# A change to a kernel

A Trainium2 kernel in Tile for eight cores. Each change is traced through the code before it is run; then its result is given, and at the end why.

## The reference

~~~python
import math
import jax, jax.numpy as jnp
from jax import lax
import numpy as np
D_MODEL = 2048
BATCH = 1
SEQ = 256
DEPTH = 1
CHUNK = 64
D_MIX = D_MODEL
HEAD_DIM = 128
D_A = D_MIX // 2
D_B = D_MIX - D_A
H_A = D_A // HEAD_DIM
H_B = D_B // HEAD_DIM
LEFT_CHUNKS = 8
BAND = (LEFT_CHUNKS + 1) * CHUNK
MAX_REL = 128
IDX_H = 16
IDX_D = 64
TOPK_MAX = 256
Q_BLOCK = 128
EPS = 1e-6
SPLIT_SIZES = [D_A, D_A, D_A, D_A, D_B, D_B, D_B, D_B, IDX_H * IDX_D, IDX_D, IDX_H]
D_IN = sum(SPLIT_SIZES)
kernel_name = "hybrid_chunked_relpos_dsa_block"
def rms_norm(x, g):
    xf = x.astype(jnp.float32)
    y = xf * lax.rsqrt(jnp.mean(xf * xf, axis=-1, keepdims=True) + EPS)
    return (y * g.astype(jnp.float32)).astype(x.dtype)
def alibi_slopes(n_heads):
    return jnp.asarray([2.0 ** (-8.0 * (h + 1) / n_heads) for h in range(n_heads)], dtype=jnp.float32)
def chunked_relpos_attention(q, k, v, rel_bias):
    B, T, H, Dh = q.shape
    nc = T // CHUNK
    pad = LEFT_CHUNKS * CHUNK
    qc = q.reshape(B, nc, CHUNK, H, Dh)
    kp = jnp.pad(k, ((0, 0), (pad, 0), (0, 0), (0, 0)))
    vp = jnp.pad(v, ((0, 0), (pad, 0), (0, 0), (0, 0)))
    band = jnp.arange(nc)[:, None] * CHUNK + jnp.arange(BAND)[None, :]
    kb = kp[:, band]
    vb = vp[:, band]
    key_pos = band - pad
    q_pos = jnp.arange(T).reshape(nc, CHUNK)
    valid = key_pos >= 0
    rel = jnp.clip(q_pos[:, :, None] - key_pos[:, None, :], -MAX_REL, MAX_REL) + MAX_REL
    bias = rel_bias.astype(jnp.float32)[:, rel]
    s = jnp.einsum('bcqhd,bckhd->bhcqk', qc, kb).astype(jnp.float32) * (Dh ** -0.5) + bias[None]
    s = jnp.where(valid[None, None, :, None, :], s, -jnp.inf)
    p = jax.nn.softmax(s, axis=-1).astype(v.dtype)
    o = jnp.einsum('bhcqk,bckhd->bcqhd', p, vb)
    return o.reshape(B, T, H, Dh)
def dsa_sparse_attention(q, k, v, q_idx, k_idx, w_idx, slopes):
    B, T, H, Dh = q.shape
    top = min(TOPK_MAX, T // 4)
    nb = T // Q_BLOCK
    key_chunk = jnp.arange(T) // CHUNK
    idx_scale = (IDX_H ** -0.5) * (IDX_D ** -0.5)
    gather = jax.vmap(lambda arr, ii: arr[ii])
    def block(i):
        start = i * Q_BLOCK
        qb = lax.dynamic_slice_in_dim(q, start, Q_BLOCK, axis=1)
        qib = lax.dynamic_slice_in_dim(q_idx, start, Q_BLOCK, axis=1)
        wib = lax.dynamic_slice_in_dim(w_idx, start, Q_BLOCK, axis=1)
        q_pos = start + jnp.arange(Q_BLOCK)
        logits = jnp.einsum('bqhd,bsd->bqhs', qib, k_idx).astype(jnp.float32)
        score = jnp.einsum('bqh,bqhs->bqs', wib.astype(jnp.float32) * idx_scale, jax.nn.relu(logits))
        admissible = key_chunk[None, :] <= (q_pos // CHUNK)[:, None]
        score = jnp.where(admissible[None], score, -jnp.inf)
        sel_score, sel = lax.top_k(score, top)
        sel_valid = jnp.isfinite(sel_score)
        kg = gather(k, sel)
        vg = gather(v, sel)
        s = jnp.einsum('bqhd,bqjhd->bhqj', qb, kg).astype(jnp.float32) * (Dh ** -0.5)
        dist = jnp.abs(q_pos[None, :, None] - sel).astype(jnp.float32)
        s = s - slopes[None, :, None, None] * dist[:, None]
        s = jnp.where(sel_valid[:, None], s, -jnp.inf)
        p = jax.nn.softmax(s, axis=-1).astype(v.dtype)
        return jnp.einsum('bhqj,bqjhd->bqhd', p, vg)
    out = lax.map(block, jnp.arange(nb))
    return jnp.transpose(out, (1, 0, 2, 3, 4)).reshape(B, T, H, Dh)
def setup_float32(seed: int = 0) -> dict:
    key = jax.random.key(0)
    kx, kg, kin, krb, kout, kf = jax.random.split(key, 6)
    x = jax.random.normal(kx, (BATCH, SEQ, D_MODEL), jnp.float32)
    norm_gain = 1.0 + 0.01 * jax.random.normal(kg, (DEPTH, D_MODEL), jnp.float32)
    w_in = jax.random.normal(kin, (DEPTH, D_MODEL, D_IN), jnp.float32) * (D_MODEL ** -0.5)
    rel_bias = 0.5 * jax.random.normal(krb, (DEPTH, H_A, 2 * MAX_REL + 1), jnp.float32)
    w_out = jax.random.normal(kout, (DEPTH, D_MIX, D_MODEL), jnp.float32) * (D_MIX ** -0.5)
    final_gain = 1.0 + 0.01 * jax.random.normal(kf, (D_MODEL,), jnp.float32)
    return {"x": x, "norm_gain": norm_gain, "w_in": w_in, "rel_bias": rel_bias,
            "w_out": w_out, "final_gain": final_gain}
def reference_float32(x, norm_gain, w_in, rel_bias, w_out, final_gain):
    B, T, _ = x.shape
    offsets = [int(o) for o in np.cumsum(SPLIT_SIZES)[:-1]]
    slopes = alibi_slopes(H_B)
    for l in range(DEPTH):
        h = rms_norm(x, norm_gain[l])
        proj = jnp.einsum('btd,de->bte', h, w_in[l])
        qa, ka, va, ga, qb, kb, vb, gb, qi, ki, wi = jnp.split(proj, offsets, axis=-1)
        heads = lambda t, n: t.reshape(B, T, n, HEAD_DIM)
        out_a = chunked_relpos_attention(heads(qa, H_A), heads(ka, H_A), heads(va, H_A), rel_bias[l])
        out_b = dsa_sparse_attention(heads(qb, H_B), heads(kb, H_B), heads(vb, H_B),
                                     qi.reshape(B, T, IDX_H, IDX_D), ki, wi, slopes)
        ya = out_a.reshape(B, T, D_A) * jax.nn.silu(ga)
        yb = out_b.reshape(B, T, D_B) * jax.nn.silu(gb)
        y = jnp.concatenate([ya, yb], axis=-1)
        x = x + jnp.einsum('bte,ed->btd', y, w_out[l])
    return rms_norm(x, final_gain)
_drawn_inputs = setup_float32
def setup_float32(seed=0):
    import zlib
    import numpy as np
    out = dict(_drawn_inputs(seed))
    spreads = {}
    factors = {}
    for name, (base, spread) in spreads.items():
        noise = np.random.default_rng([zlib.crc32(name.encode()), seed]).standard_normal(out[name].shape)
        drawn = base * np.exp(spread * noise) if base else spread * noise
        out[name] = __import__('jax').numpy.asarray(drawn.astype(out[name].dtype))
    for name, factor in factors.items():
        out[name] = (out[name] * factor).astype(out[name].dtype)
    return out
def setup_inputs():
    return {k: jnp.asarray(v).astype(jnp.bfloat16) for k, v in setup_float32(0).items()}
def reference(**inputs):
    out = reference_float32(**{k: v.astype(jnp.float32) for k, v in inputs.items()})
    return jax.tree.map(lambda v: v.astype(jnp.bfloat16), out)
~~~

## The kernel

This version passes the check below.

~~~python
import numpy as np
import ml_dtypes
import concourse.bass as bass
from concourse import mybir
BF = mybir.dt.bfloat16
F16 = mybir.dt.float16
F32 = mybir.dt.float32
ALU = mybir.AluOpType
ACT = mybir.ActivationFunctionType
AX = mybir.AxisListType
NEG = -1.0e30
D = 2048
EPS = 1e-6
def input_shard_spec():
    eight = ("core_a", "core_b", "hbm")
    return {"w_out": (None, None, eight), "final_gain": (eight,)}
def _tables():
    bf = ml_dtypes.bfloat16
    tab = np.zeros((8, 128, 40), np.float32)
    chunk = np.zeros((8, 24, 256), np.float32)
    alibi = np.zeros((8, 2, 384), np.float32)
    for r in range(8):
        is_b, j = r // 4, r % 4
        for i in range(2):
            slope = 2.0 ** (-8.0 * (2 * j + i + 1) / 8)
            alibi[r, i] = -slope * np.abs(np.arange(384) - 127)
        for c in range(3):
            chunk[r, c * 8:c * 8 + 8] = np.where(np.arange(256) // 64 <= c + 1, 0.0, NEG)
        for p in range(128):
            h = p % 16
            tab[r, p, h] = 1.0
            tab[r, p, 16 + h % 2 * 8 + h // 2] = 1.0
            tab[r, p, 32 + p % 8] = 1.0
    return tab.astype(bf), chunk.astype(bf), alibi.astype(bf)
def kernel(tc, ins, outs):
    nc = tc.nc
    with tc.manual_schedule():
        _body(tc, nc, ins, outs)
def _body(tc, nc, ins, outs):
    x, w_in, w_out = ins["x"][0], ins["w_in"][0], ins["w_out"][0]
    ng, rb, fg, out = ins["norm_gain"][0], ins["rel_bias"][0], ins["final_gain"], outs[0][0]
    tab_np, chunk_np, alibi_np = _tables()
    tab_d = nc.inline_tensor(tab_np)
    chunk_d = nc.inline_tensor(chunk_np)
    alibi_d = nc.inline_tensor(alibi_np)
    posvec = nc.dram_tensor("posvec", [2, 2, 384], BF)
    with tc.sbuf_pool(name="sb", bufs=1) as sb, tc.psum_pool(name="ps", bufs=1) as ps:
        def bank(i, shape=(128, 512), dt=F32):
            return ps.tile(list(shape), dt, name=f"bank{i}")
        zeros = sb.tile([128, 256], BF, name="zeros")
        nc.vector.memset(zeros[:], 0.0)
        eps = sb.tile([128, 1], F32, name="eps")
        nc.vector.memset(eps[:], EPS)
        identt = sb.tile([128, 128], BF, name="identt")
        nc.gpsimd.memset(identt[:], 0.0)
        nc.gpsimd.affine_select(out=identt[:], in_=identt[:], compare_op=ALU.not_equal, fill=1.0, base=0, pattern=[[-1, 128]], channel_multiplier=1)
        pe = nc.tensor.partition_id()
        pe_b, pe_j = nc.tensor.snap(pe // 4), nc.tensor.snap(pe % 4)
        chain = []
        def after(h, name):
            tc.add_manual_dep(h.ins, name, mybir.DependencyInfo(mybir.DependencyClass.Sync, mybir.DependencyReason.DATA), reason="pace the loads")
        def load(dst, src, depth=None):
            h = nc.sync.dma_start(out=dst, in_=src)
            if depth and len(chain) >= depth:
                after(h, chain[-depth].ins.name)
            chain.append(h)
            return h
        xs = sb.tile([128, 2, 2, 1024], BF, name="xs")
        grow = sb.tile([32, 128], BF, name="grow")
        nc.vector.memset(grow[:], 0.0)
        nc.scalar.dma_start(out=grow[0:16], in_=ng.rearrange("(m p) -> m p", m=16))
        gcol = sb.tile([128, 32], BF, name="gcol")
        for lh in range(2):
            for t in range(2):
                eng = nc.scalar if lh else nc.sync
                eng.dma_start(out=xs[:, t, lh], in_=x[t * 128:(t + 1) * 128, lh * 1024:(lh + 1) * 1024])
        dummy = sb.tile([128, 2], F32, name="dummy")
        nc.scalar.activation(dummy[:], zeros[:, 0:2], ACT.Sqrt)
        ident = identt[:]
        sp = nc.sync.partition_id()
        sp_b, sp_j = nc.sync.snap(sp // 4), nc.sync.snap(sp % 4)
        gp = nc.gpsimd.partition_id()
        gp_j = nc.gpsimd.snap(gp % 4)
        rbj = rb[bass.ds(gp_j * 2, 2), :]
        nc.gpsimd.dma_start(out=posvec[0, :, 0:256], in_=rbj[:, 1:257])
        nc.gpsimd.dma_start(out=posvec[0, :, 256:384], in_=rbj[:, 256:257].broadcast_to([2, 128]))
        nc.gpsimd.dma_start(out=posvec[1], in_=alibi_d[bass.ds(gp, 1)].rearrange("o h n -> (o h) n"))
        warm = bank(6)
        NW = 7
        for i in range(NW):
            nc.tensor.matmul(warm[:, 0:256], zeros[:, 0:128], zeros[:], start=(i == 0), stop=(i == NW - 1))
        wv = w_in.rearrange("(h k p) c -> h p k c", h=2, p=128)
        wki = sb.tile([128, 2, 80], BF, name="wki")
        wqi = sb.tile([128, 8, 256], BF, name="wqi")
        tab = sb.tile([128, 40], BF, name="tab")
        chunk = sb.tile([24, 256], BF, name="chunk")
        ksel = sb.tile([128, 4, 128], BF, name="ksel")
        nc.vector.memset(ksel[:], 0.0)
        wq = sb.tile([128, 2, 8, 256], BF, name="wq")
        def load_piece(ws, s, pc, depth=4):
            lh, q4 = pc // 2, pc % 2
            return load(ws[:, lh, q4 * 4:q4 * 4 + 4], wv[lh, :, q4 * 4:q4 * 4 + 4, bass.ds(sp_b * 4096 + sp_j * 256 + s * 1024, 256)], depth=depth)
        def load_two(ws, s, k, depth=4):
            lh, k = k // 8, k % 8
            return load(ws[:, lh, k:k + 2], wv[lh, :, k:k + 2, bass.ds(sp_b * 4096 + sp_j * 256 + s * 1024, 256)], depth=depth)
        def load_wqi(k):
            load(wqi[:, k:k + 2], wv[bass.ds(sp_b, 1), :, k:k + 2, bass.ds(sp_j * 256 + 8192, 256)].rearrange("h p k c -> p (h k) c"))
        load_two(wq, 0, 0)
        load_two(wq, 0, 2, None)
        load_two(wq, 0, 4, None)
        load_wqi(0)
        load_wqi(2)
        load(wki[:], wv[bass.ds(sp_b, 1), :, bass.ds(sp_j * 2, 2), 9216:9296].rearrange("h p k c -> p (h k) c"))
        load_wqi(4)
        load_wqi(6)
        tab_in = nc.gpsimd.dma_start(out=tab[:], in_=tab_d[bass.ds(gp, 1)].rearrange("o p c -> (o p) c"))
        after(tab_in, chain[0].ins.name)
        nc.gpsimd.dma_start(out=chunk[:], in_=chunk_d[bass.ds(gp, 1)].rearrange("o p c -> (o p) c"))
        r16, hsel, d8 = tab[:, 0:16], tab[:, 16:32], tab[:, 32:40]
        def load_section(s, name):
            ws = sb.tile([128, 2, 8, 256], BF, name=name)
            for pc in range(4):
                load_piece(ws, s, pc)
            return ws
        load_two(wq, 0, 6, None)
        load_two(wq, 0, 8, None)
        load_two(wq, 0, 10, None)
        wq2 = load_two(wq, 0, 12, None)
        wq3 = load_two(wq, 0, 14, None)
        wk = load_section(1, "wk")
        bias = sb.tile([128, 2, 256], BF, name="bias")
        toep = bass.AP(tensor=posvec, offset=0, ap=[[768, 2], [1, 128], [384, 2], [1, 256]])
        nc.sync.dma_start(out=bias[:], in_=toep[bass.ds(sp_b, 1)].rearrange("o p h q -> (o p) h q"))
        wg = load_section(3, "wg")
        wvv = load_section(2, "wvv")
        xres = sb.tile([128, 2, 256], BF, name="xres")
        load(xres[:], x[:, bass.ds(sp * 256, 256)].rearrange("(t p) c -> p t c", p=128), depth=4)
        fgb = sb.tile([128, 256], BF, name="fgb")
        load(fgb[:], fg.rearrange("(o c) -> o c", o=1).broadcast_to([128, 256]), depth=4)
        wo = sb.tile([128, 16, 256], BF, name="wo")
        wov = w_out.rearrange("(k p) c -> p k c", p=128)
        late_wo = []
        for i in range(4):
            late_wo.append(load(wo[:, i * 4:i * 4 + 4], wov[:, i * 4:i * 4 + 4], depth=4))
        qx = sb.tile([128, 8, 2, 3, 8], F16, name="qx")
        qx_all = sb.tile([128, 8, 2, 3, 8], F16, name="qx_all")
        kx = sb.tile([64, 256], F16, name="kx")
        kx_all = sb.tile([128, 4, 256], F16, name="kx_all")
        mask_mine = sb.tile([24, 256], BF, name="mask_mine")
        masks = [sb.tile([128, 2, 256], BF, name=f"mask{t}") for t in range(2)]
        y_mine = [sb.tile([128, 2, 128], BF, name=f"y{t}") for t in range(2)]
        y_all = [[sb.tile([128, 8, 128], BF, name=f"yall{t}{h}") for h in range(2)] for t in range(2)]
        z_mine = [sb.tile([128, 128], F32, name=f"z{t}") for t in range(2)]
        pieces = [[(0, 168), (168, 256)], [(0, 128), (128, 192), (192, 256)]]
        z_all = [sb.tile([128, 8, 128], F32, name=f"zall{t}") for t in range(2)]
        ss_mine = [sb.tile([128, 2 + t], F32, name=f"ss{t}") for t in range(2)]
        ss_all = [sb.tile([128, 8, 2 + t], F32, name=f"ssall{t}") for t in range(2)]
        kiT = sb.tile([128, 256], F16, name="kiT")
        qiT = sb.tile([128, 3, 128], F16, name="qiT")
        wi = sb.tile([80, 8, 24], F16, name="wi")
        wi_all = sb.tile([128, 24], F16, name="wi_all")
        selw = sb.tile([128, 3 * 136], F16, name="selw")
        hexp = sb.tile([128, 128], F16, name="hexp")
        nc.vector.memset(qiT[:], 0.0)
        for t in range(2):
            nc.vector.memset(masks[t][:, 0], 0.0)
        nc.vector.memset(masks[0][0:64, 1], 0.0)
        dve_b = nc.vector.snap(nc.vector.partition_id() // 4)
        nc.vector.memset(selw[:], 0.0)
        shared = [qx_all[:], kx_all[:], wi_all[:]] + [m[:, 1] for m in masks] + [y[:] for ys in y_all for y in ys] + [z[:] for z in z_all + ss_all]
        with tc.collective(replica_groups=[list(range(8))], shared_outs=shared, sems=16) as cc:
            hT = sb.tile([128, 2, 8, 256], F16, name="hT")
            gf = sb.tile([128, 2, 8], F32, name="gf")
            ssq = sb.tile([128, 2, 2], F32, name="ssq")
            junk = sb.tile([128, 1024], BF, name="junk")
            junk2 = sb.tile([128, 1024], BF, name="junk2")
            ND = 5
            def square_act(t, lh):
                nc.scalar.activation(junk[:], xs[:, t, lh], ACT.Square, accum_out=ssq[:, t, lh:lh + 1])
            def square_dve(t, lh, n0=0, n1=1024, i=None):
                i = lh if i is None else i
                nc.vector.scalar_tensor_tensor(junk2[:, n0:n1], xs[:, t, lh, n0:n1], 1.0, xs[:, t, lh, n0:n1], ALU.mult, ALU.mult, accum_out=ssq[:, t, i:i + 1])
            square_act(0, 0)
            for b in range(4):
                nc.vector.transpose(gcol[b * 32:b * 32 + 32], grow[:, b * 32:b * 32 + 32])
            nc.vector.tensor_copy(gf[:].rearrange("p h k -> p (h k)"), gcol[:, 0:16])
            for lh in range(2):
                b0, b1, b2 = [bank(3 * lh + i, (128, 4, 256), BF) for i in range(3)]
                blocks = [b0[:, 0], b0[:, 1]] + [b1[:, k] for k in range(3)] + [b2[:, k] for k in range(3)]
                for t in range(2):
                    xv = xs[:, t, lh].rearrange("p (k m) -> p m k", k=8)
                    ts = slice(t * 128, (t + 1) * 128)
                    for k in (0, 1, 5, 6, 7, 2, 3, 4):
                        nc.tensor.transpose(blocks[k][:, ts], xv[:, :, k], ident)
                for k in range(ND):
                    nc.vector.tensor_scalar(hT[:, lh, k], blocks[k], gf[:, lh, k:k + 1], None, ALU.mult)
                for k in range(ND, 8):
                    nc.scalar.activation(hT[:, lh, k], blocks[k], ACT.Copy, scale=gf[:, lh, k:k + 1])
            def proj_feat(w, pp, pieces):
                for pc in pieces:
                    for k in range(pc % 2 * 4, pc % 2 * 4 + 4):
                        for h in range(2):
                            nc.tensor.matmul(pp[:, h * 256:h * 256 + 256], w[:, pc // 2, k, h * 128:(h + 1) * 128], hT[:, pc // 2, k], start=(pc == 0 and k == 0 and h == 0), stop=(pc == 3 and k == 7 and h == 1))
            ppq = bank(7)
            def half_piece(w, pp, pc, ks):
                for k in ks:
                    for h in range(2):
                        nc.tensor.matmul(pp[:, h * 256:h * 256 + 256], w[:, pc // 2, pc % 2 * 4 + k, h * 128:(h + 1) * 128], hT[:, pc // 2, pc % 2 * 4 + k], start=(pc == 0 and k == 0 and h == 0), stop=(pc == 3 and k == 3 and h == 1))
            proj_feat(wq, ppq, [0])
            half_piece(wq, ppq, 1, (0, 1))
            hflat = hT[:].rearrange("p a k t -> p (a k) t")
            square_act(1, 0)
            square_act(0, 1)
            square_dve(1, 1)
            pqi = [bank(0), bank(1)]
            def index_q(ks):
                for k in ks:
                    for c in range(2):
                        nc.tensor.matmul(pqi[c][:, 0:192], wqi[:, k, c * 128:(c + 1) * 128], hflat[:, bass.ds(pe_b * 8 + k, 1), 64:256].rearrange("p o t -> p (o t)"), start=(k == 0), stop=(k == 7))
            index_q(range(4))
            pki = bank(2)
            for i in range(2):
                nc.tensor.matmul(pki[0:80, 0:256], wki[:, i], hflat[:, bass.ds(pe_b * 8 + pe_j * 2 + i, 1), :].rearrange("p o t -> p (o t)"), start=(i == 0), stop=(i == 1))
            nc.vector.tensor_copy(kx[:], pki[0:64, 0:256])
            nc.vector.tensor_copy(wi[64:80].rearrange("p s (t i) -> p t s i", t=3), pki[64:80, 64:256].rearrange("p (t s i) -> p t s i", t=3, s=8))
            inc = cc.remote_dma_broadcast_einops(kx_all[:], kx[:], remote_sem=cc.sems[1], repeat="R (m i) f -> S (R i) m f", sizes={"m": 4})
            cc.wait_inc(cc.sems[1], inc, acquire=[kx_all[:]])
            inc = cc.remote_dma_broadcast_einops(wi_all[:], wi[64:80], remote_sem=cc.sems[15], rearrange="R h S f -> S (R h) f")
            cc.wait_inc(cc.sems[15], inc, acquire=[wi_all[:]])
            for m in range(4):
                nc.gpsimd.tensor_copy(ksel[:, m].rearrange("p (d c) -> p d c", d=2)[:, :, m * 16:m * 16 + 16], r16.unsqueeze(1).broadcast_to([128, 2, 16]))
            index_q(range(4, 8))
            ms = sb.tile([128, 2], F32, name="ms")
            nc.vector.reduce_sum(ms[:], ssq[:], axis=AX.X)
            nc.scalar.activation(ms[:], ms[:], ACT.Sqrt, scale=1.0 / D, bias=eps[:])
            qx_out = None
            for c in range(2):
                o, i_ = qx[:, :, c].rearrange("p s t i -> p t s i"), pqi[c][:, 0:192].rearrange("p (t s i) -> p t s i", t=3, s=8)
                out_c = nc.vector.tensor_copy(o, i_) if c == 0 else nc.scalar.activation(o, i_, ACT.Copy)
                qx_out = qx_out or out_c
            rstd = sb.tile([128, 2], F32, name="rstd")
            nc.vector.reciprocal(rstd[:], ms[:])
            rstd_h = sb.tile([128, 2], F32, name="rstd_h")
            rstd_r = sb.tile([128, 2], F16, name="rstd_r")
            nc.vector.tensor_copy(rstd_r[:], rstd[:])
            after(wq3, qx_out.ins.name)
            nc.vector.tensor_scalar(rstd_h[:], rstd[:], 0.5, None, ALU.mult)
            inc = cc.remote_dma_broadcast_einops(
                qx_all[:].rearrange("p r c t i -> p r (c t i)"), qx[:].rearrange("p s c t i -> p s (c t i)"),
                remote_sem=cc.sems[0], rearrange="R p S f -> S p R f")
            cc.wait_inc(cc.sems[0], inc, acquire=[qx_all[:]])
            nc.gpsimd.tensor_copy(hexp[:].rearrange("p (h i) -> p h i", h=16), hsel.unsqueeze(2).broadcast_to([128, 16, 8]))
            half_piece(wq, ppq, 1, (2, 3))
            def one_q(k, h, c0=0, c1=256):
                nc.tensor.matmul(ppq[:, h * 256 + c0:h * 256 + c1], wq[:, 1, k, h * 128:(h + 1) * 128], hT[:, 1, k, c0:c1], start=False, stop=(k == 7 and h == 1))
            rest_q = iter([(0, 0), (0, 1), (1, 0), (1, 1, 0, 128), (1, 1, 128, 256)] + [(k, h) for k in range(2, 8) for h in range(2)])
            def more_q(n):
                for _ in range(n):
                    one_q(*next(rest_q))
            more_q(3)
            pr = bank(3)
            for t in range(2):
                nc.tensor.matmul(pr[:, t * 128:(t + 1) * 128], rstd_r[:, t:t + 1].broadcast_to([128, 128]), ident, start=(t == 0), stop=(t == 1))
            rbc = sb.tile([128, 256], F32, name="rbc")
            nc.vector.tensor_copy(rbc[:], pr[:, 0:256])
            rb2 = rbc[:].unsqueeze(1).broadcast_to([128, 2, 256])
            more_q(1)
            pk = bank(4)
            for m in range(4):
                nc.tensor.matmul(pk[:, 0:256], ksel[:, m], kx_all[:, m], start=(m == 0), stop=(m == 3))
            qv = qx_all[:].rearrange("p (kh j) c t i -> p kh (j c) (t i)", kh=2)
            def queries(hf):
                rows = slice(64 * hf, 64 * hf + 64)
                o = qiT[rows, :, 64 * hf:64 * hf + 64].rearrange("p t (g i) -> p g t i", g=8)
                a, b = [qv[rows, kh].rearrange("p g (t i) -> p g t i", t=3) for kh in range(2)]
                nc.vector.tensor_tensor(o, a, b, ALU.add)
            queries(0)
            queries(1)
            nc.vector.tensor_tensor(kiT[:], pk[:, 0:256], rbc[:], ALU.mult)
            more_q(3)
            pw = bank(0)[:, 0:24]
            nc.tensor.matmul(pw, hexp[:], wi_all[:], start=True, stop=True)
            nc.vector.tensor_tensor(selw[:].rearrange("p (t x) -> p t x", x=136)[:, :, 0:8], pw.rearrange("p (t i) -> p t i", t=3), d8.unsqueeze(1).broadcast_to([128, 3, 8]), ALU.mult)
            more_q(4)
            relu = sb.tile([128, 3, 256], F16, name="relu")
            for c, b in ((2, 1), (1, 2), (0, 4)):
                pl, n = bank(b), 64 * (c + 2)
                nc.tensor.matmul(pl[:, 0:n], qiT[:, c], kiT[:, 0:n], start=True, stop=True)
                if c != 1:
                    nc.scalar.activation(relu[:, c, 0:n], pl[:, 0:n], ACT.Relu)
                else:
                    nc.vector.tensor_scalar(relu[:, c, 0:n], pl[:, 0:n], 0.0, None, ALU.max)
            more_q(3)
            qT = sb.tile([128, 2, 256], BF, name="qT")
            kT = sb.tile([128, 2, 256], BF, name="kT")
            ppk = bank(6)
            psc = bank(3)
            for c in (2, 1, 0):
                n = 64 * (c + 2)
                nc.tensor.matmul(psc[:, 0:n], selw[:, c * 128:c * 128 + 128], relu[:, c, 0:n], start=(c == 2), stop=(c == 0))
            more_q(3)
            score = sb.tile([24, 256], F32, name="score")
            m8 = sb.tile([24, 8, 8], F32, name="m8")
            nc.vector.tensor_tensor(score[:], psc[0:24, 0:256], chunk[:], ALU.add)
            for i in range(8):
                nc.vector.max(m8[:, i], score[:])
                nc.vector.match_replace(score[:], m8[:, i], score[:], -3.0e38)
            mask_out = nc.vector.tensor_scalar(mask_mine[:, ::-1], score[:], -2.0e38, NEG, ALU.is_gt, ALU.mult)
            after(late_wo[0], mask_out.ins.name)
            kr = sb.tile([128, 512], F32, name="kr")
            qr = sb.tile([128, 512], F32, name="qr")
            nc.gpsimd.memset(bias[0:64, :, 0:64], NEG)
            nc.scalar.activation(qr[:], ppq[:], ACT.Copy, scale=float(128 ** -0.5))
            nc.scalar.activation(dummy[:], zeros[:, 0:2], ACT.Exp)
            nc.gpsimd.tensor_tensor(qT[:], qr[:].rearrange("p (a b) -> p a b", a=2), rb2, ALU.mult)
            proj_feat(wk, ppk, [0, 1, 2, 3])
            nc.scalar.activation(kr[:], ppk[:], ACT.Copy)
            nc.gpsimd.tensor_tensor(kT[:, :, ::-1], kr[:].rearrange("p (a b) -> p a b", a=2), rb2, ALU.mult)
            inc = cc.remote_dma_broadcast_einops(masks[0][64:128, 1], mask_mine[0:8], remote_sem=cc.sems[2], repeat="R p f -> S (R p) f")
            cc.wait_inc(cc.sems[2], inc, acquire=[masks[0][64:128, 1]])
            inc = cc.remote_dma_broadcast_einops(masks[1][:, 1], mask_mine[8:24], remote_sem=cc.sems[3], repeat="R (c p) f -> S (c R p) f", sizes={"c": 2})
            cc.wait_inc(cc.sems[3], inc, acquire=[masks[1][:, 1]])
            S = [[bank(1), bank(0)], [bank(2), bank(7)]]
            ppg = bank(5)
            proj_feat(wg, ppg, [0, 1])
            half_piece(wg, ppg, 2, (0, 1))
            for t in range(2):
                n = 128 * (t + 1)
                for h in range(2):
                    nc.tensor.matmul(S[t][h][:, 0:n], qT[:, h, t * 128:(t + 1) * 128], kT[:, h, 256 - n:256], start=True, stop=True)
            half_piece(wg, ppg, 2, (2, 3))
            proj_feat(wg, ppg, [3])
            nm = sb.tile([128, 4], F32, name="nm")
            rs = sb.tile([128, 4], F32, name="rs")
            ri = sb.tile([128, 4], F32, name="ri")
            P = [sb.tile([128, 2, 128 * (t + 1)], BF, name=f"P{t}") for t in range(2)]
            PT = [sb.tile([128, 2 * (t + 1), 128], BF, name=f"PT{t}") for t in range(2)]
            sg = sb.tile([128, 2, 256], F32, name="sg")
            gs = sb.tile([128, 512], F32, name="gs")
            gr = sb.tile([128, 512], F32, name="gr")
            th = sb.tile([128, 512], F32, name="th")
            V = sb.tile([128, 2, 256], BF, name="V")
            def soft_max(t, h):
                n, i = 128 * (t + 1), 2 * t + h
                nc.vector.tensor_tensor_reduce(S[t][h][:, 0:n], S[t][h][:, 0:n], masks[t][:, bass.ds(dve_b, 1), 256 - n:256].rearrange("p o n -> p (o n)"), -1.0, 3.0e38, ALU.add, ALU.min, nm[:, i:i + 1])
            def soft_exp(t, h):
                n, i = 128 * (t + 1), 2 * t + h
                nc.scalar.activation(P[t][:, h, ::-1], S[t][h][:, 0:n], ACT.Exp, scale=-1.0, bias=nm[:, i:i + 1], accum_out=rs[:, i:i + 1])
            def soft_inv(t, h):
                i = 2 * t + h
                nc.vector.reciprocal(ri[:, i:i + 1], rs[:, i:i + 1])
            def soft_norm(t, h):
                i = 2 * t + h
                nc.vector.tensor_scalar(P[t][:, h], P[t][:, h], ri[:, i:i + 1], None, ALU.mult)
            def values(t, h, ks):
                for k in ks:
                    nc.tensor.matmul(pv[t][h][:, 0:128], hT[:, k // 8, k % 8, t * 128:(t + 1) * 128], wvv[:, k // 8, k % 8, h * 128:(h + 1) * 128], start=(k == 0), stop=(k == 15))
            def values_out(t, h):
                v = V[:, t, h * 128:(h + 1) * 128]
                nc.scalar.activation(v, pv[t][h][:, 0:128], ACT.Copy, scale=rstd_h[:, t:t + 1])
            def attend_t(t):
                tp = bank((3, 2)[t], (128, 4, 256), BF)
                n = t + 1
                for h in range(2):
                    for i in range(n):
                        nc.tensor.transpose(tp[:].rearrange("p a b -> p (a b)")[:, (h * n + i) * 128:(h * n + i + 1) * 128], P[t][:, h, i * 128:(i + 1) * 128], ident)
                return tp
            def attend_copy(t, tp):
                src, dst = tp[:].rearrange("p a b -> p (a b)")[:, 0:256 * (t + 1)], PT[t][:].rearrange("p a b -> p (a b)")
                nc.vector.tensor_copy(dst, src)
            def attend_v(t, h, po):
                n = t + 1
                for i in range(n):
                    nc.tensor.matmul(po[:, h * 128:(h + 1) * 128], V[:, i, h * 128:(h + 1) * 128], PT[t][:, h * n + i], start=(i == 0), stop=(i == n - 1))
            def send_y(t, po, h):
                nc.vector.tensor_tensor(y_mine[t][:, h], po[:, h * 128:(h + 1) * 128], sg[:, h, t * 128:(t + 1) * 128], ALU.mult)
                sem = cc.sems[4 + 2 * t + h]
                inc = cc.remote_dma_broadcast_einops(y_all[t][h][:], y_mine[t][:, h], remote_sem=sem, repeat="R p f -> S p R f")
                cc.wait_inc(sem, inc, acquire=[y_all[t][h][:]])
            def halves(a, t):
                return a[:].rearrange("p (h n) -> p h n", h=2)[:, :, t * 128:(t + 1) * 128]
            def gate_raw(t):
                nc.scalar.activation(halves(gr, t), halves(ppg, t), ACT.Copy)
                nc.gpsimd.tensor_tensor(halves(gs, t), halves(gr, t), rb2[:, :, t * 128:(t + 1) * 128], ALU.mult)
            def gate_tanh(t):
                nc.scalar.activation(halves(th, t), halves(gs, t), ACT.Tanh, scale=0.5)
            def gate(t):
                nc.vector.scalar_tensor_tensor(sg[:, :, t * 128:(t + 1) * 128], halves(th, t), 1.0, halves(gs, t), ALU.add, ALU.mult)
            for t in range(2):
                for h in range(2):
                    sc = S[t][h][:, 0:128 * (t + 1)]
                    nc.vector.tensor_tensor(sc, sc, bias[:, h, 0:128 * (t + 1)], ALU.add)
            pv = [[bank(4), bank(6)], [bank(1), bank(5)]]
            for t in range(2):
                for h in range(2):
                    soft_max(t, h)
            gate_raw(0)
            soft_exp(0, 0)
            soft_exp(0, 1)
            soft_exp(1, 0)
            gate_tanh(0)
            soft_exp(1, 1)
            soft_inv(0, 0)
            soft_inv(0, 1)
            for h in range(2):
                soft_norm(0, h)
            pz = [[bank(4), bank(6)], [bank(7), bank(1), bank(0)]]
            def out_proj(t, c, h, ks=range(8)):
                c0, c1 = pieces[t][c]
                for k in ks:
                    nc.tensor.matmul(pz[t][c][:, 0:c1 - c0], y_all[t][h][:, k], wo[:, k * 2 + h, c0:c1], start=False, stop=(h == 1 and k == 7))
            values(0, 0, range(16))
            values_out(0, 0)
            soft_inv(1, 0)
            soft_norm(1, 0)
            values(0, 1, range(13))
            tp = attend_t(0)
            values(0, 1, range(13, 16))
            values_out(0, 1)
            gate_raw(1)
            attend_copy(0, tp)
            soft_inv(1, 1)
            gate(0)
            soft_norm(1, 1)
            values(1, 0, range(9))
            po0 = [bank(0), bank(7)]
            attend_v(0, 0, po0[0])
            send_y(0, po0[0], 0)
            values(1, 0, range(9, 13))
            attend_v(0, 1, po0[1])
            send_y(0, po0[1], 1)
            values(1, 0, range(13, 16))
            values_out(1, 0)
            gate_tanh(1)
            tp = attend_t(1)
            attend_copy(1, tp)
            gate(1)
            values(1, 1, range(12))
            po1 = bank(3)
            attend_v(1, 0, po1)
            send_y(1, po1, 0)
            values(1, 1, range(12, 16))
            values_out(1, 1)
            nc.scalar.activation(dummy[:], zeros[:, 0:2], ACT.Sqrt)
            for t in range(2):
                for p, (c0, c1) in zip(pz[t], pieces[t]):
                    nc.tensor.matmul(p[:, 0:c1 - c0], ident, xres[:, t, c0:c1], start=True, stop=False)
            out_proj(0, 0, 0, range(4))
            attend_v(1, 1, po1)
            send_y(1, po1, 1)
            out_proj(0, 0, 0, range(4, 8))
            zj = sb.tile([128, 256], F32, name="zj")
            o_sb = sb.tile([128, 2, 2048], BF, name="o_sb")
            tot = sb.tile([128, 2], F32, name="tot")
            fr = sb.tile([128, 2], F32, name="fr")
            def total(t):
                nc.vector.reduce_sum(tot[:, t:t + 1], ss_all[t][:].rearrange("p r n -> p (r n)"), axis=AX.X)
                nc.scalar.activation(tot[:, t:t + 1], tot[:, t:t + 1], ACT.Sqrt, scale=1.0 / D, bias=eps[:])
            def gather(dst, src, sem):
                inc = cc.remote_dma_broadcast_einops(dst, src, remote_sem=cc.sems[sem], repeat="R p f -> S p R f")
                cc.wait_inc(cc.sems[sem], inc, acquire=[dst])
            sem_of = iter(range(8, 16))
            def square_z(t, c):
                p = pz[t][c][:, 0:pieces[t][c][1] - pieces[t][c][0]]
                nc.scalar.activation(zj[:, 0:p.shape[1]], p, ACT.Square, accum_out=ss_mine[t][:, c:c + 1])
            def gain_z(t, c):
                c0, c1 = pieces[t][c]
                nc.vector.tensor_tensor(z_mine[t][:, c0 // 2:c1 // 2].bitcast(BF), pz[t][c][:, 0:c1 - c0], fgb[:, c0:c1], ALU.mult)
            def send_z(t, c):
                c0, c1 = pieces[t][c]
                gather(z_all[t][:, :, c0 // 2:c1 // 2], z_mine[t][:, c0 // 2:c1 // 2], next(sem_of))
            def send_ss(t):
                gather(ss_all[t][:], ss_mine[t][:], next(sem_of))
            def scale_first(t):
                o, z = o_sb[:, t].rearrange("p (r c) -> p r c", r=8), z_all[t][:].bitcast(BF)
                nc.vector.tensor_scalar(o[:, 0:2], z[:, 0:2], fr[:, t:t + 1], None, ALU.mult)
            def finish(t):
                o, z = o_sb[:, t].rearrange("p (r c) -> p r c", r=8), z_all[t][:].bitcast(BF)
                rows = slice(t * 128, (t + 1) * 128)
                nc.scalar.activation(o[:, 6:8], z[:, 6:8], ACT.Copy, scale=fr[:, t:t + 1])
                for r0 in (0, 2, 4)[1 - t:]:
                    nc.vector.tensor_scalar(o[:, r0:r0 + 2], z[:, r0:r0 + 2], fr[:, t:t + 1], None, ALU.mult)
                for eng, r0, r1 in (((nc.sync, 0, 2), (nc.sync, 2, 4), (nc.sync, 4, 8)), ((nc.sync, 0, 2), (nc.gpsimd, 2, 4), (nc.scalar, 6, 8), (nc.sync, 4, 6)))[t]:
                    eng.dma_start(out=out[rows, r0 * 256:r1 * 256], in_=o_sb[:, t, r0 * 256:r1 * 256])
            def columns(t, c):
                for h in range(2):
                    if (t, c, h) != (0, 0, 0):
                        out_proj(t, c, h)
                first, then = (square_z, gain_z) if c == len(pieces[t]) - 1 else (gain_z, square_z)
                first(t, c)
                if (t, c) == (1, 0):
                    total(0)
                    square_z(t, c)
                    return
                if (t, c) == (1, 2):
                    scale_first(0)
                then(t, c)
            def inverse(t):
                nc.vector.reciprocal(fr[:, t:t + 1], tot[:, t:t + 1])
            columns(0, 0)
            send_z(0, 0)
            columns(0, 1)
            send_ss(0)
            send_z(0, 1)
            columns(1, 0)
            send_z(1, 0)
            columns(1, 1)
            send_z(1, 1)
            inverse(0)
            columns(1, 2)
            send_ss(1)
            send_z(1, 2)
            finish(0)
            total(1)
            inverse(1)
            finish(1)
~~~

## The check

Each version is built for the chip and then run in the instruction-level simulator with its race detector on. The run must end, and the outputs must be finite and agree with the reference within bounds. A version can fail by a data race, a semaphore race, a deadlock, NaN or inf, wrong values, a read of memory that it has not written, or a refusal by the build. The simulator fills memory that was never written with NaN and refuses most reads of bytes that still belong to an earlier tile. Tile gives a tile its slot at its first write; tiles of one tag take their slots in the order in which the code first writes them, while other ready work may be reordered; a deadlock over slots is found when the kernel is built.

## Change 1, to the kernel above

~~~diff
--- before.py
+++ after.py
@@ -108,9 +108,9 @@
         load_two(wq, 0, 0)
         load_two(wq, 0, 2, None)
         load_two(wq, 0, 4, None)
+        load(wki[:], wv[bass.ds(sp_b, 1), :, bass.ds(sp_j * 2, 2), 9216:9296].rearrange("h p k c -> p (h k) c"))
         load_wqi(0)
         load_wqi(2)
-        load(wki[:], wv[bass.ds(sp_b, 1), :, bass.ds(sp_j * 2, 2), 9216:9296].rearrange("h p k c -> p (h k) c"))
         load_wqi(4)
         load_wqi(6)
         tab_in = nc.gpsimd.dma_start(out=tab[:], in_=tab_d[bass.ds(gp, 1)].rearrange("o p c -> (o p) c"))
@@ -171,19 +171,21 @@
         with tc.collective(replica_groups=[list(range(8))], shared_outs=shared, sems=16) as cc:
             hT = sb.tile([128, 2, 8, 256], F16, name="hT")
             gf = sb.tile([128, 2, 8], F32, name="gf")
-            ssq = sb.tile([128, 2, 2], F32, name="ssq")
+            ssq = sb.tile([128, 2, 4], F32, name="ssq")
+            nc.vector.memset(ssq[:], 0.0)
             junk = sb.tile([128, 1024], BF, name="junk")
             junk2 = sb.tile([128, 1024], BF, name="junk2")
             ND = 5
-            def square_act(t, lh):
-                nc.scalar.activation(junk[:], xs[:, t, lh], ACT.Square, accum_out=ssq[:, t, lh:lh + 1])
-            def square_dve(t, lh, n0=0, n1=1024, i=None):
-                i = lh if i is None else i
+            def square_act(t, lh, i, n0=0, n1=1024):
+                nc.scalar.activation(junk[:, n0:n1], xs[:, t, lh, n0:n1], ACT.Square, accum_out=ssq[:, t, i:i + 1])
+            def square_dve(t, lh, i, n0=0, n1=1024):
                 nc.vector.scalar_tensor_tensor(junk2[:, n0:n1], xs[:, t, lh, n0:n1], 1.0, xs[:, t, lh, n0:n1], ALU.mult, ALU.mult, accum_out=ssq[:, t, i:i + 1])
-            square_act(0, 0)
+            square_act(0, 0, 0, 0, 512)
+            square_act(1, 0, 0, 0, 512)
             for b in range(4):
                 nc.vector.transpose(gcol[b * 32:b * 32 + 32], grow[:, b * 32:b * 32 + 32])
             nc.vector.tensor_copy(gf[:].rearrange("p h k -> p (h k)"), gcol[:, 0:16])
+            square_dve(0, 0, 1, 512, 1024)
             for lh in range(2):
                 b0, b1, b2 = [bank(3 * lh + i, (128, 4, 256), BF) for i in range(3)]
                 blocks = [b0[:, 0], b0[:, 1]] + [b1[:, k] for k in range(3)] + [b2[:, k] for k in range(3)]
@@ -209,65 +211,66 @@
             proj_feat(wq, ppq, [0])
             half_piece(wq, ppq, 1, (0, 1))
             hflat = hT[:].rearrange("p a k t -> p (a k) t")
-            square_act(1, 0)
-            square_act(0, 1)
-            square_dve(1, 1)
+            square_act(1, 0, 1, 512, 1024)
+            square_act(0, 1, 2)
+            square_dve(1, 1, 2, 0, 512)
             pqi = [bank(0), bank(1)]
             def index_q(ks):
                 for k in ks:
                     for c in range(2):
                         nc.tensor.matmul(pqi[c][:, 0:192], wqi[:, k, c * 128:(c + 1) * 128], hflat[:, bass.ds(pe_b * 8 + k, 1), 64:256].rearrange("p o t -> p (o t)"), start=(k == 0), stop=(k == 7))
-            index_q(range(4))
             pki = bank(2)
             for i in range(2):
                 nc.tensor.matmul(pki[0:80, 0:256], wki[:, i], hflat[:, bass.ds(pe_b * 8 + pe_j * 2 + i, 1), :].rearrange("p o t -> p (o t)"), start=(i == 0), stop=(i == 1))
-            nc.vector.tensor_copy(kx[:], pki[0:64, 0:256])
-            nc.vector.tensor_copy(wi[64:80].rearrange("p s (t i) -> p t s i", t=3), pki[64:80, 64:256].rearrange("p (t s i) -> p t s i", t=3, s=8))
+            kxc = nc.vector.tensor_copy(kx[:], pki[0:64, 0:256])
+            after(wq2, kxc.ins.name)
             inc = cc.remote_dma_broadcast_einops(kx_all[:], kx[:], remote_sem=cc.sems[1], repeat="R (m i) f -> S (R i) m f", sizes={"m": 4})
             cc.wait_inc(cc.sems[1], inc, acquire=[kx_all[:]])
+            for m in range(4):
+                nc.gpsimd.tensor_copy(ksel[:, m].rearrange("p (d c) -> p d c", d=2)[:, :, m * 16:m * 16 + 16], r16.unsqueeze(1).broadcast_to([128, 2, 16]))
+            nc.gpsimd.tensor_copy(hexp[:].rearrange("p (h i) -> p h i", h=16), hsel.unsqueeze(2).broadcast_to([128, 16, 8]))
+            square_dve(1, 1, 3, 512, 1024)
+            index_q(range(8))
+            ms = sb.tile([128, 2], F32, name="ms")
+            stat = nc.vector.reduce_sum(ms[:], ssq[:], axis=AX.X)
+            after(wq3, stat.ins.name)
+            for c in range(2):
+                o, i_ = qx[:, :, c].rearrange("p s t i -> p t s i"), pqi[c][:, 0:192].rearrange("p (t s i) -> p t s i", t=3, s=8)
+                nc.vector.tensor_copy(o, i_) if c == 0 else nc.scalar.activation(o, i_, ACT.Copy)
+            inc = cc.remote_dma_broadcast_einops(
+                qx_all[:].rearrange("p r c t i -> p r (c t i)"), qx[:].rearrange("p s c t i -> p s (c t i)"),
+                remote_sem=cc.sems[0], rearrange="R p S f -> S p R f")
+            cc.wait_inc(cc.sems[0], inc, acquire=[qx_all[:]])
+            nc.vector.tensor_copy(wi[64:80].rearrange("p s (t i) -> p t s i", t=3), pki[64:80, 64:256].rearrange("p (t s i) -> p t s i", t=3, s=8))
             inc = cc.remote_dma_broadcast_einops(wi_all[:], wi[64:80], remote_sem=cc.sems[15], rearrange="R h S f -> S (R h) f")
             cc.wait_inc(cc.sems[15], inc, acquire=[wi_all[:]])
-            for m in range(4):
-                nc.gpsimd.tensor_copy(ksel[:, m].rearrange("p (d c) -> p d c", d=2)[:, :, m * 16:m * 16 + 16], r16.unsqueeze(1).broadcast_to([128, 2, 16]))
-            index_q(range(4, 8))
-            ms = sb.tile([128, 2], F32, name="ms")
-            nc.vector.reduce_sum(ms[:], ssq[:], axis=AX.X)
             nc.scalar.activation(ms[:], ms[:], ACT.Sqrt, scale=1.0 / D, bias=eps[:])
-            qx_out = None
-            for c in range(2):
-                o, i_ = qx[:, :, c].rearrange("p s t i -> p t s i"), pqi[c][:, 0:192].rearrange("p (t s i) -> p t s i", t=3, s=8)
-                out_c = nc.vector.tensor_copy(o, i_) if c == 0 else nc.scalar.activation(o, i_, ACT.Copy)
-                qx_out = qx_out or out_c
             rstd = sb.tile([128, 2], F32, name="rstd")
             nc.vector.reciprocal(rstd[:], ms[:])
             rstd_h = sb.tile([128, 2], F32, name="rstd_h")
             rstd_r = sb.tile([128, 2], F16, name="rstd_r")
             nc.vector.tensor_copy(rstd_r[:], rstd[:])
-            after(wq3, qx_out.ins.name)
             nc.vector.tensor_scalar(rstd_h[:], rstd[:], 0.5, None, ALU.mult)
-            inc = cc.remote_dma_broadcast_einops(
-                qx_all[:].rearrange("p r c t i -> p r (c t i)"), qx[:].rearrange("p s c t i -> p s (c t i)"),
-                remote_sem=cc.sems[0], rearrange="R p S f -> S p R f")
-            cc.wait_inc(cc.sems[0], inc, acquire=[qx_all[:]])
-            nc.gpsimd.tensor_copy(hexp[:].rearrange("p (h i) -> p h i", h=16), hsel.unsqueeze(2).broadcast_to([128, 16, 8]))
             half_piece(wq, ppq, 1, (2, 3))
-            def one_q(k, h, c0=0, c1=256):
-                nc.tensor.matmul(ppq[:, h * 256 + c0:h * 256 + c1], wq[:, 1, k, h * 128:(h + 1) * 128], hT[:, 1, k, c0:c1], start=False, stop=(k == 7 and h == 1))
-            rest_q = iter([(0, 0), (0, 1), (1, 0), (1, 1, 0, 128), (1, 1, 128, 256)] + [(k, h) for k in range(2, 8) for h in range(2)])
+            def one_q(k, h):
+                nc.tensor.matmul(ppq[:, h * 256:h * 256 + 256], wq[:, 1, k, h * 128:(h + 1) * 128], hT[:, 1, k], start=False, stop=(k == 7 and h == 1))
+            rest_q = iter([(k, h) for k in range(8) for h in range(2)])
             def more_q(n):
                 for _ in range(n):
                     one_q(*next(rest_q))
-            more_q(3)
+            more_q(6)
+            pk = bank(4)
+            def keys(ms):
+                for m in ms:
+                    nc.tensor.matmul(pk[:, 0:256], ksel[:, m], kx_all[:, m], start=(m == 0), stop=(m == 3))
+            keys((0,))
             pr = bank(3)
             for t in range(2):
                 nc.tensor.matmul(pr[:, t * 128:(t + 1) * 128], rstd_r[:, t:t + 1].broadcast_to([128, 128]), ident, start=(t == 0), stop=(t == 1))
             rbc = sb.tile([128, 256], F32, name="rbc")
-            nc.vector.tensor_copy(rbc[:], pr[:, 0:256])
+            nc.scalar.activation(rbc[:], pr[:, 0:256], ACT.Copy)
             rb2 = rbc[:].unsqueeze(1).broadcast_to([128, 2, 256])
-            more_q(1)
-            pk = bank(4)
-            for m in range(4):
-                nc.tensor.matmul(pk[:, 0:256], ksel[:, m], kx_all[:, m], start=(m == 0), stop=(m == 3))
+            keys((1, 2, 3))
             qv = qx_all[:].rearrange("p (kh j) c t i -> p kh (j c) (t i)", kh=2)
             def queries(hf):
                 rows = slice(64 * hf, 64 * hf + 64)
@@ -277,7 +280,7 @@
             queries(0)
             queries(1)
             nc.vector.tensor_tensor(kiT[:], pk[:, 0:256], rbc[:], ALU.mult)
-            more_q(3)
+            more_q(2)
             pw = bank(0)[:, 0:24]
             nc.tensor.matmul(pw, hexp[:], wi_all[:], start=True, stop=True)
             nc.vector.tensor_tensor(selw[:].rearrange("p (t x) -> p t x", x=136)[:, :, 0:8], pw.rearrange("p (t i) -> p t i", t=3), d8.unsqueeze(1).broadcast_to([128, 3, 8]), ALU.mult)
@@ -290,7 +293,7 @@
                     nc.scalar.activation(relu[:, c, 0:n], pl[:, 0:n], ACT.Relu)
                 else:
                     nc.vector.tensor_scalar(relu[:, c, 0:n], pl[:, 0:n], 0.0, None, ALU.max)
-            more_q(3)
+            more_q(4)
             qT = sb.tile([128, 2, 256], BF, name="qT")
             kT = sb.tile([128, 2, 256], BF, name="kT")
             ppk = bank(6)
@@ -298,7 +301,6 @@
             for c in (2, 1, 0):
                 n = 64 * (c + 2)
                 nc.tensor.matmul(psc[:, 0:n], selw[:, c * 128:c * 128 + 128], relu[:, c, 0:n], start=(c == 2), stop=(c == 0))
-            more_q(3)
             score = sb.tile([24, 256], F32, name="score")
             m8 = sb.tile([24, 8, 8], F32, name="m8")
             nc.vector.tensor_tensor(score[:], psc[0:24, 0:256], chunk[:], ALU.add)
~~~

### Trace

1. Hunks in order.
 - Loads: `load(wki...)` moves ahead of `load_wqi(0)` on the sync queue; same tile, same source.
 - Statistics: `ssq` becomes [128, 2, 4] with a memset; `square_act` and `square_dve` take a column `i` and a range `n0:n1`.
 - Index section: `pki` matmuls (bank 2) precede all of `index_q` (banks 0, 1). `wq2` is paced on the `kx` copy and `wq3` on the `reduce_sum`. `ksel` and `hexp` copies move up; the `wi` copy and its broadcast (sems[15]) move after the `qx` broadcast (sems[0]).
 - `one_q` loses its column split; `rest_q` has new length; the `more_q` calls change.
 - `pk` (bank 4) is accumulated in two parts around `pr` (bank 3); `rbc` is written by ScalarE.

2. Load order. Does anything index `chain` by position? `after(tab_in, chain[0].ins.name)` still names `load_two(wq, 0, 0)`. The first piece of `wk` uses `chain[-4]`: the last four entries are still wq 8, 10, 12, 14. `load_wqi` and the moved `wki` load pass no depth. Nothing shifts.

3. Coverage of `ssq`. Is every square counted once?
 - t=0: column 0 is ScalarE on lh 0, 0:512; column 1 is VectorE on lh 0, 512:1024; column 2 is ScalarE on lh 1, 0:1024; column 3 keeps the memset zero.
 - t=1: column 0 is lh 0, 0:512; column 1 is lh 0, 512:1024; column 2 is lh 1, 0:512; column 3 is lh 1, 512:1024.
 Each row sums 2048 elements. `reduce_sum(ms[:], ssq[:], axis=AX.X)` reduces [128, 2, 4] to [128, 2]. Column (0, 3), the only one without a square, is written by `nc.vector.memset(ssq[:], 0.0)`, so no NaN is read. Whether `accum_out` adds or overwrites, a zero start gives the same number. The memset and the ScalarE accumulations overlap in bytes, an ordinary write after write that Tile semaphores order. Both inputs of the VectorE square are the same slice, so they start in the same quadrant.

4. Do the new pacing edges close a cycle? `after(wq2, kxc.ins.name)` makes the load of lh 1, k 12-8=4 and 5 wait for the `kx` copy, and everything behind it on the sync queue waits too.
 What `kxc` needs: on TensorE, in order, the transposes (from `xs`), `proj_feat(wq, ppq, [0])` (lh 0, k 0..3: loads 0 and 2), `half_piece(wq, ppq, 1, (0, 1))` (lh 0, k 4, 5: load 4), then the `pki` matmuls (`wki` and `hT`). All these loads stand before `wq2`. On VectorE, before `kxc`, stand `gf` (from `grow`, scalar queue), the squares of `xs` and the `hT` scalings. Nothing ahead of `kxc` waits on `wq2`.
 Correction of one figure: load 12 has lh = 12 // 8 = 1 and k = 12 % 8 = 4, so it covers k 4 and 5 as stated.

5. `after(wq3, stat.ins.name)`: `stat` needs the VectorE squares and the ScalarE squares, which need only `xs`. ScalarE before them has the `hT` copies, which need the transposes and `gf`. The VectorE queue ahead of `stat` contains `kxc` and `square_dve(1, 1, 3, 512, 1024)`. No reader of lh 1, k 6 or 7 is ahead of them. The two edges are met in queue order: `wq2`, then `wq3`. `wk`, `bias` and later loads sit behind these, as they sat behind `wq3` earlier, and their readers are all later than `stat`.

6. Does `index_q(range(8))` lose its flags or its bank? `start=(k == 0)` opens each of banks 0 and 1 once, `stop=(k == 7)` closes. `pki` is in bank 2, opened at i == 0. These banks' former tiles are transpose blocks of lh 0, read by the `hT` scalings, whose completion the matmuls need anyway. The `wqi` loads are before `wq2`, so the matmuls can run. VectorE reads `pki` while TensorE writes banks 0 and 1: different banks. `qx` copies read bank 0 on VectorE and bank 1 on ScalarE: also apart.

7. The `pki` tile now lives longer: the `wi` copy reads `pki[64:80, 64:256]` after the `qx` copies. The next tile in bank 2 is `pl` for c=1, many instructions later; its first write waits on that read's release. `wi` on VectorE depends on nothing later on TensorE.

8. Remote traffic. Do the reordered broadcasts meet a wrong wait? Each uses its own semaphore: 1 for `kx_all`, 0 for `qx_all`, 15 for `wi_all`. The late iterator `sem_of` hands out 8..14 over seven gathers (five z, two ss), so 15 stays single-use. Every core follows the same order, and no core's send of `kx` needs another core's `qx` or `wi`. Sources are written first: `kxc`, both halves of `qx`, then `wi`. If the sender sits in order behind `ksel` and `hexp`, those need only `tab` and the earlier `ksel` memset. `tab` waits for `chain[0]`, a finished early load. The issuing engine inside the collective helper is not printed, but no order shown here forms a loop.

9. Count of `rest_q`: 8 × 2 = 16 entries. Calls now: 6 after `half_piece`, 2 before `pw`, the untouched 4 after `selw`, 4 after the relu loop; the call after `psc` is gone. 6 + 2 + 4 + 4 = 16, so no StopIteration and no unfinished contraction. First trips (0,0), (0,1); sixth (2,1); the pair before `pw` is k=3; then k=4, 5; the last is (7, 1), which sets stop. Lh 0 is covered by pieces 0, (0,1) and (2,3). `qr` reads `ppq` afterwards. k up to 3 uses loads 8 and 10; k 4, 5 uses `wq2`; k 6, 7 uses `wq3`, both released long before by steps 4 and 5.

10. Split `keys`. `keys((0,))` sets start in bank 4, `pr` opens bank 3, `keys((1, 2, 3))` goes on in bank 4 with stop at m=3. The Trainium skill's PSUM page says `first_mm` clears only the bank containing its output, so `pr` leaves bank 4's bits set, and the interleaved `ppq` matmuls are in bank 7. The sum over four `m` is whole. `keys((0,))` reads `ksel`, written in all four slices, and `kx_all`, acquired through `cc.wait_inc`.

11. `rbc` through ScalarE: an fp32 PSUM read and fp32 SBUF write by `ACT.Copy`, allowed; the skill's ScalarE page lists copy as filler in every set. Chain: Sqrt (ScalarE), `reciprocal` and `rstd_r` (VectorE), `pr` (TensorE), `rbc` (ScalarE), `kiT` (VectorE). Could ScalarE be blocked earlier? Before `rbc` it has the second `qx` copy, which needs `index_q`, then Sqrt. TensorE before `pr` waits for `kx_all` only. No loop. `psc` later takes bank 3 and waits for the `rbc` read.

12. `ms` is reduced early and square-rooted later, in place; `reciprocal` comes after. `rstd_h`, `hexp`, `wi_all` all have their writes before `values_out` and `pw`. `qx_out` has no remaining use. Growth in `ssq` is 16 bytes per partition.

13. Weighing. No wrong count, missing write or cycle was met. The riskiest new access is the `wq2` load held back behind `kxc`, closed by `half_piece(wq, ppq, 1, (0, 1))`, which needs only loads 0, 2 and 4 ahead of the `pki` matmuls. The remaining doubt is the unprinted issue engine of the broadcasts. The forecast is a pass.

Verdict before the run: it passes the check (chance of passing: 86 in 100).

### Result

The version passed the check.

## Why change 1 passed

A near version gave wrong values:

~~~text
AssertionError: relative error 8.130191e-02 > 2e-2
assert 0.08130190615363901 < 0.02
~~~

From that version to this one:

~~~diff
--- before.py
+++ after.py
@@ -172,5 +172,6 @@
             hT = sb.tile([128, 2, 8, 256], F16, name="hT")
             gf = sb.tile([128, 2, 8], F32, name="gf")
-            ssq = sb.tile([128, 2, 3], F32, name="ssq")
+            ssq = sb.tile([128, 2, 4], F32, name="ssq")
+            nc.vector.memset(ssq[:], 0.0)
             junk = sb.tile([128, 1024], BF, name="junk")
             junk2 = sb.tile([128, 1024], BF, name="junk2")
@@ -222,5 +223,6 @@
             for i in range(2):
                 nc.tensor.matmul(pki[0:80, 0:256], wki[:, i], hflat[:, bass.ds(pe_b * 8 + pe_j * 2 + i, 1), :].rearrange("p o t -> p (o t)"), start=(i == 0), stop=(i == 1))
-            nc.vector.tensor_copy(kx[:], pki[0:64, 0:256])
+            kxc = nc.vector.tensor_copy(kx[:], pki[0:64, 0:256])
+            after(wq2, kxc.ins.name)
             inc = cc.remote_dma_broadcast_einops(kx_all[:], kx[:], remote_sem=cc.sems[1], repeat="R (m i) f -> S (R i) m f", sizes={"m": 4})
             cc.wait_inc(cc.sems[1], inc, acquire=[kx_all[:]])
@@ -228,5 +230,5 @@
                 nc.gpsimd.tensor_copy(ksel[:, m].rearrange("p (d c) -> p d c", d=2)[:, :, m * 16:m * 16 + 16], r16.unsqueeze(1).broadcast_to([128, 2, 16]))
             nc.gpsimd.tensor_copy(hexp[:].rearrange("p (h i) -> p h i", h=16), hsel.unsqueeze(2).broadcast_to([128, 16, 8]))
-            square_dve(1, 1, 1, 512, 1024)
+            square_dve(1, 1, 3, 512, 1024)
             index_q(range(8))
             ms = sb.tile([128, 2], F32, name="ms")
@@ -257,5 +259,5 @@
                 for _ in range(n):
                     one_q(*next(rest_q))
-            more_q(4)
+            more_q(6)
             pk = bank(4)
             def keys(ms):
@@ -283,5 +285,5 @@
             nc.tensor.matmul(pw, hexp[:], wi_all[:], start=True, stop=True)
             nc.vector.tensor_tensor(selw[:].rearrange("p (t x) -> p t x", x=136)[:, :, 0:8], pw.rearrange("p (t i) -> p t i", t=3), d8.unsqueeze(1).broadcast_to([128, 3, 8]), ALU.mult)
-            more_q(3)
+            more_q(4)
             relu = sb.tile([128, 3, 256], F16, name="relu")
             for c, b in ((2, 1), (1, 2), (0, 4)):
@@ -292,5 +294,5 @@
                 else:
                     nc.vector.tensor_scalar(relu[:, c, 0:n], pl[:, 0:n], 0.0, None, ALU.max)
-            more_q(3)
+            more_q(4)
             qT = sb.tile([128, 2, 256], BF, name="qT")
             kT = sb.tile([128, 2, 256], BF, name="kT")
@@ -300,5 +302,4 @@
                 n = 64 * (c + 2)
                 nc.tensor.matmul(psc[:, 0:n], selw[:, c * 128:c * 128 + 128], relu[:, c, 0:n], start=(c == 2), stop=(c == 0))
-            more_q(4)
             score = sb.tile([24, 256], F32, name="score")
             m8 = sb.tile([24, 8, 8], F32, name="m8")
~~~

The place most easily broken is the split of the sum of squares over `ssq`. For t=1 four partial sums exist: `square_act(1, 0, 0, 0, 512)`, `square_act(1, 0, 1, 512, 1024)`, `square_dve(1, 1, 2, 0, 512)` and `square_dve(1, 1, 3, 512, 1024)`. Each covers 512 of 2048 elements and each has its own column. For t=0 three partials fill columns 0 to 2, and `nc.vector.memset(ssq[:], 0.0)` supplies column 3, which `reduce_sum` also reads.

The near version had three columns and `square_dve(1, 1, 1, 512, 1024)`. That wrote column 1 of t=1 a second time, after `square_act(1, 0, 1, 512, 1024)`. One partial was lost, so about a quarter of the sum was missing for rows 128 to 255, and their `rstd` was about sqrt(4/3) = 1.155 times too large. The values stay finite, which fits the message's relative error of 8.13e-02.

The deciding rule is that `accum_out` replaces its destination column. The message and the code bear it out: had the second write added, the near version's sum would have been complete. The first kernel also passes with an `ssq` that it never zeroes, although unwritten memory holds NaN. The near version's `more_q` counts, 4 + 2 + 3 + 3 + 4, also total 16, and its missing `wq2` edge only paces a load, so neither explains the error. No four-column version without the memset is shown.

On a chip. No chip run of this version is shown, and a pass in the simulator leaves that open.

The trace in hindsight. The forecast was right. Step 3 decided it: it lists four distinct columns for t=1 and the zeroed column 3 for t=0, which is what the near version lacked, though step 13 names the `wq2` load as the riskiest access instead.

Step 11 is false in "TensorE before `pr` waits for `kx_all` only": `half_piece(wq, ppq, 1, (2, 3))` and `more_q(6)` also need wq loads 6, 8 and 10, and `keys((0,))` needs `ksel`. Those loads precede `wq2`, so no loop follows. Step 10 is false in "the interleaved `ppq` matmuls": only the `pr` matmuls stand between `keys((0,))` and `keys((1, 2, 3))`; its conclusion about bank 4 holds.

Recounts hold: 6 + 2 + 4 + 4 = 16, seven late gathers on semaphores 8 to 14, 16 bytes of growth. Step 8 left the broadcasts' issuing engine open; the pass shows no deadlock there in the simulator.

To carry over. When a change splits a reduction into more `accum_out` partials, list every (row tile, column) pair: each partial needs its own column, and every column that the final reduce reads needs a writer or a zero fill.
